# A change to a kernel

A Trainium2 kernel in Tile. Each change is traced through the code before it is run; then its result is given, and at the end why.

## The inputs

From the reference program:

~~~python
D_MODEL = 1024
BATCH = 1
SEQ = 256
DEPTH = 1
GRID_W = 64
CTX_LEN = 256
N_HEADS_M = 4
HEAD_DIM_M = 128
W_M = N_HEADS_M * HEAD_DIM_M
N_HEADS_H = 4
HEAD_DIM_H = 128
W_H = N_HEADS_H * HEAD_DIM_H
CONV_K = 3
CHUNK_M = 64
CHUNK_H = 32
N_EXPERTS = 32
TOP_K = 4
D_EXPERT = D_MODEL
SWIGLU_LIMIT = 7.0
SWIGLU_ALPHA = 1.702
MOE_BLOCK = 256
EPS = 1e-6
SPLIT_SIZES = (2 * W_M, W_M, W_M, W_H, W_H, W_H, 2 * W_H, D_MODEL, D_MODEL, 4 * N_HEADS_M)
SPLIT_POINTS = tuple(np.cumsum(SPLIT_SIZES)[:-1].tolist())
N_IN = int(sum(SPLIT_SIZES))
kernel_name = 'hybrid_mlstm_hgrn2_moe_dit'
_drawn_inputs = setup_inputs
def setup_inputs(seed: int = 0) -> dict:
    key = jax.random.key(seed)
    ks = jax.random.split(key, 32)
    nrm = jax.random.normal
    D, F, E, H = D_MODEL, D_EXPERT, N_EXPERTS, N_HEADS_M
    i_bias = 0.1 * nrm(ks[10], (DEPTH, 2, H))
    f_bias = 3.0 + 3.0 * jax.random.uniform(ks[11], (DEPTH, 2, H))
    b_in = jnp.concatenate([0.02 * nrm(ks[12], (DEPTH, N_IN - 4 * H)),
                            jnp.concatenate([i_bias, f_bias], axis=1).reshape(DEPTH, 4 * H)], axis=-1)
    return {
        'x': nrm(ks[0], (BATCH, SEQ, D)),
        'c': nrm(ks[1], (BATCH, D)),
        'ctx': nrm(ks[2], (BATCH, CTX_LEN, D)),
        'c_ctx': nrm(ks[3], (D,)),
        'w_ada': 0.5 * D ** -0.5 * nrm(ks[4], (DEPTH, D, 6 * D)),
        'b_ada': 0.02 * nrm(ks[5], (DEPTH, 6 * D)),
        'norm_mix_pre': 1.0 + 0.05 * nrm(ks[6], (DEPTH, D)),
        'norm_mix_post': 1.0 + 0.05 * nrm(ks[7], (DEPTH, D)),
        'norm_ffn_pre': 1.0 + 0.05 * nrm(ks[8], (DEPTH, D)),
        'norm_ffn_post': 1.0 + 0.05 * nrm(ks[9], (DEPTH, D)),
        'w_in': D ** -0.5 * nrm(ks[13], (DEPTH, D, N_IN)),
        'b_in': b_in,
        'conv_w': (CONV_K * CONV_K) ** -0.5 * nrm(ks[14], (DEPTH, CONV_K, CONV_K, 2 * W_M)),
        'lb_raw': 0.1 * nrm(ks[15], (DEPTH + 1, 2, W_H)),
        'm_norm': 1.0 + 0.05 * nrm(ks[16], (DEPTH, W_M)),
        'h_norm': 1.0 + 0.05 * nrm(ks[17], (DEPTH, W_H)),
        'w_pa': W_M ** -0.5 * nrm(ks[18], (DEPTH, W_M, D)),
        'w_pb': W_H ** -0.5 * nrm(ks[19], (DEPTH, W_H, D)),
        'w_out': D ** -0.5 * nrm(ks[20], (DEPTH, D, D)),
        'w_router': D ** -0.5 * nrm(ks[21], (DEPTH, D, E)),
        'b_router': 0.01 * nrm(ks[22], (DEPTH, E)),
        'w_gu': D ** -0.5 * nrm(ks[23], (DEPTH, E, D, 2 * F)),
        'b_gu': 0.02 * nrm(ks[24], (DEPTH, E, 2 * F)),
        'w_dn': F ** -0.5 * nrm(ks[25], (DEPTH, E, F, D)),
        'b_dn': 0.02 * nrm(ks[26], (DEPTH, E, D)),
    }
def setup_inputs(seed=0):
    import zlib
    import numpy as np
    out = dict(_drawn_inputs(seed))
    spreads = {}
    factors = {'norm_ffn_post': 3.786, 'lb_raw': 8.0, 'b_router': 4.083, 'b_gu': 8.0, 'b_dn': 8.0}
    for name, (base, spread) in spreads.items():
        noise = np.random.default_rng([zlib.crc32(name.encode()), seed]).standard_normal(out[name].shape)
        drawn = base * np.exp(spread * noise) if base else spread * noise
        out[name] = __import__('jax').numpy.asarray(drawn.astype(out[name].dtype))
    for name, factor in factors.items():
        out[name] = (out[name] * factor).astype(out[name].dtype)
    return out
~~~

## The kernel

This version passes the check below. Parts that the changes do not touch are left out, as marked.

~~~python
from contextlib import ExitStack
import concourse.bass as bass
import concourse.tile as tile
from concourse import mybir
from concourse._compat import with_exitstack
F32 = mybir.dt.float32
F32R = mybir.dt.float32r
BF = mybir.dt.bfloat16
I32 = mybir.dt.int32
U32 = mybir.dt.uint32
AF = mybir.ActivationFunctionType
OP = mybir.AluOpType
AX = mybir.AxisListType
PSUM = bass.MemoryType.PSUM
P = 128
D = 1024
KB = 8
T = 256
NTOK = 512
HM = 4
E = 32
CAP = 64
# ... lines 23 to 44 left out
        same = s // (2 * b) == t // (2 * b)
# ... lines 46 to 54 left out
def layer_kernel(ctx: ExitStack, tc, x, ctxt, w_ada, b_ada, n_mix_post, n_ffn_post, w_in, b_in, w_pa, w_pb, w_out,
                 w_router, b_router, w_gu, b_gu, w_dn, b_dn, consts, vecs, out, dbg=None):
# ... lines 57 to 60 left out
    w_gu, b_gu, w_dn, b_dn = w_gu[0], b_gu[0], w_dn[0], b_dn[0]
    def show(name, ap):
        if dbg is not None and name in dbg:
            nc.gpsimd.dma_start(dbg[name], ap)
    def pool(name, space=None, stack=ctx):
        kw = {} if space is None else {"space": space}
        return stack.enter_context(tc.tile_pool(name=name, bufs=1, reuse_waits="tile", **kw))
# ... lines 68 to 75 left out
    iot = cp.tile([P, CAP], F32, name="iot")
# ... lines 77 to 82 left out
    bgu = cp.tile([P, 512], F32, name="bgu")
# ... lines 84 to 91 left out
    g2n = keep.tile([P, D], F32, name="g2n")
    xr = keep.tile([P, 4 * D], F32, name="xr")
    x1, h2 = (xr[:, i * 2 * D:(i + 1) * 2 * D].rearrange("p (c d) -> p c d", c=2) for i in range(2))
    hmh = keep.tile([P, 4 * 512], F32, name="hmh")
    h_m, h_h = (hmh[:, i * D:(i + 1) * D].rearrange("p (c f) -> p c f", c=2) for i in range(2))
# ... lines 97 to 99 left out
    psm = pst.enter_context(tc.tile_pool(name="psm", bufs=1, space=PSUM, side="right", reuse_waits="tile"))
# ... lines 101 to 144 left out
    mrow = bgu
    def ada_cols(i):
        t = sp.tile([P, KB, 512], F32, name="aw", tag="aw", bufs=2)
        for h in range(2):
            nc.sync.dma_start(t[:, :, 256 * h:256 * h + 256], w_ada[:, D * h + 256 * i:D * h + 256 * i + 256]
# ... lines 150 to 161 left out
    def ada_load(c0, k):
        w = raw_tile()
        nc.sync.dma_start(w, w_ada[k * P:(k + 1) * P, c0:c0 + 2048])
        return w
    def ada_mm(bank, w, k):
        for j in range(4):
            nc.tensor.matmul(bank[32 * j:32 * j + 32, :], cs[:, k, :], w[:, 512 * j:512 * j + 512],
                             start=(k == 0), stop=(k == KB - 1), skip_group_check=True)
    banks = []
    def mm_bank():
        banks.append("mm" if len(banks) % 3 < 2 or ada_runs else "am")
        return pmm.tile([P, 512], F32, name="mm", tag=banks[-1], bufs=2 if banks[-1] == "mm" else 1)
    def half(w_, k0, nk, c0, n):
        def load(w=None):
            w = raw_tile() if w is None else w
            nc.sync.dma_start(w.rearrange("p (k f) -> p k f", f=n),
                              w_[k0 * P:(k0 + nk) * P, c0:c0 + n].rearrange("(k p) f -> p k f", p=P))
# ... lines 179 to 214 left out
    def rstd_begin(dst, src, n):
# ... lines 216 to 218 left out
        nc.scalar.activation(dst, src, AF.Ln, bias=eps, scale=1.0 / n)
# ... lines 220 to 242 left out
    def normalised(toks, r):
        sl = ss[:, 2 * r:2 * r + 2]
        with after(sqs[-2:]):
            ex = rstd_of(sl, sl, D)
# ... lines 247 to 260 left out
    def modulate(r, ks=range(KB)):
# ... lines 262 to 266 left out
        for g, pair in enumerate(pairs):
            for k in pair:
                nc.vector.tensor_scalar(xh[:, k, sl], xs[:, k], scc[:, r, k:k + 1], shc[:, r, k:k + 1], op0=OP.mult,
                                        op1=OP.add)
                last_xs[:] = [nc.scalar.activation(xs[:, k], xs[:, k], AF.Identity, scale=scc[:, r, k:k + 1],
                                                   bias=shc[:, r, k:k + 1])]
# ... lines 273 to 275 left out
    def win(c0):
        return half(w_in, 0, KB, c0, 256)
# ... lines 278 to 286 left out
    def ada_a(i):
        bank = psm.tile([P, 512], F32, name="ada", tag="O", bufs=1)
        for s in range(2):
            for j in range(4):
                nc.tensor.matmul(bank[32 * j:32 * j + 32, :], cs[:, 2 * j + s, :], ada_w[i][:, 2 * j + s],
                                 start=(s == 0), stop=(s == 1), skip_group_check=True)
        nc.vector.tensor_copy(mrow, bank)
    def ada_b(i, between=lambda: None):
# ... lines 295 to 299 left out
        col = lambda c0: cols[:, c0 + 2 * i:c0 + 2 * i + 2][:, None, :].to_broadcast([P, 2, 2])
# ... lines 301 to 306 left out
    def first_mm(u, i):
        for k in (2 * i, 2 * i + 1):
            for j in range(2):
                cs_ = slice(j * P, (j + 1) * P)
                for n, (a, b) in enumerate(((0, 0), (0, 1), (1, 0))):
                    nc.tensor.matmul(fb[u][:, j * T:(j + 1) * T], fw[u][1 + a][:, k, cs_], (xh, xl)[b][:, k, 0:T],
                                     start=(k + j + n == 0), stop=(k == KB - 1 and n == 2), skip_group_check=True)
# ... lines 314 to 321 left out
    with tc.manual_schedule():
# ... lines 323 to 330 left out
        ctmp = xr[:, 0:3 * D].rearrange("p (c d) -> p c d", c=3)
# ... lines 332 to 403 left out
    def ev_hq(j):
        def ev(b):
            nc.scalar.activation(hqT[:, j], b[:, 0:T], AF.Identity, bias=bi(HQ + j * P))
# ... lines 407 to 414 left out
    def ev_hf(r):
        def ev(b):
            if r % 4 < 2:
                sig.append(nc.scalar.activation(lf[r], b, AF.Sigmoid, bias=bi(HF + r * P)))
                sig.append(nc.scalar.activation(kk[r], b, AF.Sigmoid, bias=nb[:, r:r + 1], scale=-1.0))
            else:
                nc.scalar.activation(lf[r], b, AF.Identity, bias=bi(HF + r * P))
        return ev
    def ev_hi(cc):
        def ev(b, i):
            nc.vector.tensor_add(hi_sb[:, 2 * i:2 * i + 2, cc * 256:(cc + 1) * 256], b.rearrange("p (c f) -> p c f", c=2),
                                 bvi[:, 1:2, cc * 256:(cc + 1) * 256].to_broadcast([P, 2, 256]))
        return ev
    def log_f(r):
        nc.scalar.activation(lf[r], lf[r], AF.Ln, scale=olb[:, r:r + 1], bias=lb[:, r:r + 1])
# ... lines 430 to 440 left out
    def hgrn_head(h):
# ... lines 442 to 446 left out
        G = hq_.tile([P, 2, T], F32, name="G", tag="G_", bufs=1)
        nc.gpsimd.memset(G[:, 0, T - 1:T], 0.0)
        nc.gpsimd.memset(G[:, 1, 0:1], 0.0)
        one = cons1[:, 0:T - 1]
        nc.vector.tensor_tensor_scan(G[:, 0, 0:T - 1][:, ::-1], one, lf[rl[0]][:, T + 1:NTOK][:, ::-1], 0.0, OP.mult, OP.add)
        nc.vector.tensor_tensor_scan(G[:, 1, 1:T], one, lf[rl[1]][:, T:NTOK - 1], 0.0, OP.mult, OP.add)
        hexp.append(nc.scalar.activation(G, G, AF.Exp))
        for d in range(2):
            nc.gpsimd.tensor_tensor(G[:, d], G[:, d], kk[rl[d]][:, T:NTOK], op=OP.mult)
# ... lines 456 to 461 left out
        for d in range(2):
            qh, kh = (1, 0) if d == 0 else (0, 1)
            for li, B in enumerate(LEVELS):
# ... lines 465 to 468 left out
                ref = ref.to_broadcast([P, n, B])
# ... lines 470 to 472 left out
            first, last = (0, 1) if d == 0 else (1, 0)
# ... lines 474 to 476 left out
            hexp.append(nc.scalar.activation(Y[:, d, 2], A[:, d, last * P:(last + 1) * P], AF.Exp, bias=end))
            hexp.append(nc.scalar.activation(Y[:, d, 3], A[:, d, first * P:(first + 1) * P], AF.Exp, scale=-1.0, bias=end))
            nc.gpsimd.tensor_tensor(Y[:, d, 0:2], Y[:, d, 0:2], q2, op=OP.mult)
            nc.gpsimd.tensor_tensor(Y[:, d, 2], Y[:, d, 2], q2[:, last], op=OP.mult)
# ... lines 481 to 493 left out
        for d in range(2):
            for ch in range(2):
                nc.tensor.transpose(tr[:, d, ch], G[:, d, ch * P:(ch + 1) * P], ident)
# ... lines 497 to 508 left out
        for ch in range(2):
# ... lines 510 to 521 left out
        for ch in range(2):
# ... lines 523 to 539 left out
        for ch in range(2):
# ... lines 541 to 547 left out
    def ev_conv(blk, with_ctx):
        wcol = lambda t: cols2[:, CONV + 8 * t + blk:CONV + 8 * t + blk + 1]
        def ev(b):
            im, ci = img[blk % 4], cim[blk % 2]
            nc.scalar.activation(im[:, 1:5, 1:65], b[:, 0:T].rearrange("p (r w) -> p r w", w=64), AF.Identity,
                                 bias=bi(blk * P))
            if with_ctx:
                nc.scalar.activation(ci[:, 1:257], b[:, T:NTOK], AF.Identity, bias=bi(blk * P))
# ... lines 556 to 576 left out
    def mlstm_pool():
# ... lines 578 to 580 left out
        M["one"] = one1[0:R36].to_broadcast([R36, NTOK])
# ... lines 582 to 584 left out
    def gates():
# ... lines 586 to 607 left out
        nc.scalar.activation(ga_, ga_, AF.Ln, bias=1.0)
# ... lines 609 to 620 left out
        for d in range(2):
            nc.sync.dma_start(dr[d], ga_[32 * d:32 * d + 4, T * (1 - d):T * (2 - d)])
            nc.sync.dma_start(M["nm"][:, d], bass.AP(tensor=dr.tensor, offset=dr.offset + D * d, ap=[[0, P], [1, D]])
# ... lines 624 to 630 left out
    def silu_qk():
# ... lines 632 to 635 left out
        for h in range(HM):
            for a, n, sc in ((qT[:, h], T, float(P) ** -0.5), (kT[:, h], NTOK, None)):
# ... lines 638 to 640 left out
                if sc is None:
                    nc.vector.tensor_mul(a, a, g)
                else:
                    nc.vector.scalar_tensor_tensor(a, a, sc, g, op0=OP.mult, op1=OP.mult)
# ... lines 645 to 657 left out
    def mlstm_head(h):
# ... lines 659 to 661 left out
        for ch in range(2):
            nc.tensor.matmul(sA[:, ch], kT[:, h, T + ch * P:T + (ch + 1) * P], qT[:, h], start=True, stop=True)
        for ch in range(2):
# ... lines 665 to 667 left out
        for d in range(2):
            nc.vector.tensor_tensor(nx[:, d, 0:3:2], nm[:, d].rearrange("p (c t) -> p c t", c=2),
                                    cmask[:, d:d + 1].to_broadcast([P, 2, P]), op=OP.add)
            nc.vector.tensor_copy(nx[:, d, 1], nm[:, d, (1 - d) * P:(2 - d) * P])
        yield
        W = []
        for d in range(2):
            wt = mp.tile([P, 7, P], F32, name="wt", tag=f"wt{d}", bufs=1)
            for ch in range(2):
                exps.append(nc.scalar.activation(wt[:, 2 * ch:2 * ch + 2], nm[:, d].rearrange("p (c t) -> p c t", c=2),
                                                 AF.Exp, bias=g_col(d, 0, True, ch, h)))
            lo, hi = ((4, 6), (6, 7)) if d == 0 else ((4, 5), (5, 7))
            for ch, (a, z) in enumerate((lo, hi)):
                exps.append(nc.scalar.activation(wt[:, a:z], nx[:, d, a - 4:z - 4], AF.Exp, bias=g_col(d, 0, False, ch, h)))
# ... lines 682 to 689 left out
            W.append(wt)
        yield
        for tch in range(2):
            o = psm.tile([P, 2, P + 1], F32, name="mo_", tag="O", bufs=1)
            for d in range(2):
                wt = W[d]
# ... lines 696 to 715 left out
    def late_pool():
# ... lines 717 to 723 left out
        L["ga"], L["gb"] = (xr[:, i * 2 * D:(i + 1) * 2 * D].rearrange("p (k t) -> p k t", t=T) for i in range(2))
        L["g1n"] = lp.tile([P, D], F32, name="g1n")
# ... lines 726 to 740 left out
    def router_columns():
        t = psm.tile([P, 4, P], F32, name="s2t", tag="tr", bufs=1)
        ji = lambda a: a.rearrange("p (j i) -> p j i", j=2)
        for hf, rows_, dst in ((0, slice(64, 128, 32), s2c), (1, slice(0, 64, 32), a2c)):
            for i in range(4):
                nc.tensor.transpose(t[:, i], block_of(ada_sb[:, hf], i), ident)
            nc.vector.tensor_copy(ji(dst), t[:, :, rows_].rearrange("p i j -> p j i"))
        nc.vector.scalar_tensor_tensor(a2c, a2c, 1.0, cols[:, N_FFN:N_FFN + KB], op0=OP.add, op1=OP.mult)
        b = psm.tile([P, E], F32, name="sbp", tag="tr", bufs=1)
        for k in range(KB):
            nc.tensor.matmul(b, s2c[:, k:k + 1].to_broadcast([P, P]), wr_sb[:, k], start=(k == 0), stop=(k == KB - 1))
        nc.vector.tensor_add(br_sb, br_sb, b)
        nc.vector.tensor_tensor(wr_sb, wr_sb, a2c[:, :, None].to_broadcast([P, KB, E]), op=OP.mult)
    def ada_rows():
# ... lines 755 to 758 left out
        for i, dst, vec in ((0, L["g1n"], n_mix_post[0]), (3, g2n, n_ffn_post[0])):
            nc.sync.dma_start(dst, bass.AP(tensor=dr.tensor, offset=dr.offset + 1024 * i, ap=[[0, P], [1, D]]))
            nrm = M["mp"].tile([P, D], F32, name="nrm", tag="wt1")
            nc.sync.dma_start(nrm, bcast_rows(vec, D))
            nc.vector.tensor_mul(dst, dst, nrm)
    def ev_gate(n, c0, blk):
        def ev(b):
            nc.scalar.activation(L[n][:, blk], b[:, 0:T], AF.Identity, bias=bi(c0 + blk * P))
        return ev
    units = []
    def unit(load, run, before=None, after_=None):
# ... lines 770 to 839 left out
    for c0, n, cnt_ in ((HG, "hg", 2), (MO, "mo", 2), (GA, "ga", 4), (GB, "gb", 4)):
        for cc in range(cnt_):
            unit(win(c0 + 256 * cc), blocks_T(T, ev_gate(n, c0, 2 * cc), ev_gate(n, c0, 2 * cc + 1)),
# ... lines 843 to 848 left out
    def small_loads():
# ... lines 850 to 855 left out
        for dst, c0 in ((tri, C_TRI), (idb, C_ID), (iot, C_IOT), (ecol, C_ROW)):
            nc.gpsimd.tensor_copy(dst, tmp[:, c0:c0 + dst.shape[-1]])
        nc.sync.dma_start(wr_sb.rearrange("p (i j) e -> p i j e", j=4), w_router.rearrange("(i p j) e -> p i j e", p=P, j=4))
        nc.sync.dma_start(br_sb, bcast_rows(b_router, E))
        nc.sync.dma_start(bgu, b_gu.rearrange("e (j f) -> (e j) f", f=512))
# ... lines 861 to 881 left out
    hq_ = hg2.enter_context(tc.tile_pool(name="hq_", bufs=1, side="right", reuse_waits="tile"))
# ... lines 883 to 894 left out
    wr1 = wr2 = None
# ... lines 896 to 899 left out
    turn = [(e + E // 2) % E for e in range(E)]
    HV = 12
    HD = 3
    EH = turn[HV]
    def chunk(dtype=F32):
        n_chunk[0] += 1
        i = order[(n_chunk[0] - 1) % len(order)]
        return (wr1 if i < 3 else wr2 if i < 8 else fxh).tile([P, 4096], dtype, name="wc", tag=f"c{i}")
    def rows_of(w, e, r0, n):
        return w[e, r0:r0 + n, :] if type(e) is int else w[bass.ds(e, 1), r0:r0 + n, :].rearrange("o r f -> (o r) f")
    def load_gu(e, i, fill=True):
        t = chunk().rearrange("p (k f) -> p k f", k=2)
        rows_ = rows_of(w_gu, e, 512 * (i // 2), 512).rearrange("(p k) f -> p k f", k=4)[:, 2 * (i % 2):2 * (i % 2) + 2]
        part = lambda j, n=1: nc.sync.dma_start(t[:, j:j + n], rows_[:, j:j + n])
        if fill:
            part(0, 2)
        return t if fill else (t, part)
    def load_dn(e, i, n=4, blocks=False):
        t = chunk().rearrange("p (k f) -> p k f", k=4)
        rows_ = rows_of(w_dn, e, 512 * i, 512).rearrange("(k p) f -> p k f" if blocks else "(p k) f -> p k f", k=4)
        for j in range(0, 4, n):
            nc.sync.dma_start(t[:, j:j + n], rows_[:, j:j + n])
# ... lines 922 to 925 left out
    def first_gu(i, j):
        if len(gu_first) <= i:
            first_loads[i] = load_gu(turn[0], i, False)
# ... lines 929 to 940 left out
                (21, 1): ((first_merge, 0),),
                (22, 0): ((first_gu, 2, 1),),
                (22, 1): ((first_merge, 1),)}
    for i, u in enumerate(units[1:], 1):
        ada_runs[:] = [0] if (i, 0) in rest_at or (i, 1) in rest_at else []
        if u[2]:
            u[2]()
        cur, nxt = nxt, prep(units[i + 1] if i + 1 < len(units) else (lambda: mraw[0],))
        for j, blk in enumerate(u[1](*cur)):
            blk()
            for _ in range(rest_at.get((i, j), 0)):
                next(rest)
            if len(convs) > 2 or i > 0 and convs:
                with after(mods[-1:]):
                    convs.pop(0)()
            step(2 if work and len(work) <= 2 or i > 11 else 1)
            for f, *args in load_at.get((i, j), ()):
                if not gu_first:
                    step(100)
                    M["stack"].close()
                    vps.close()
                    fps.close()
                    wr1 = pool("wr1", stack=moe)
                    rl = pool("rl", stack=moe)
                    hb0, hb2 = (rl.tile([P, 2, D], BF, name=n) for n in ("hb0", "hb2"))
                f(*args)
        if u[3]:
            u[3]()
        if i == 1:
            with after(sig[-1:] + tps[-1:]):
                bounds()
        if i == 2:
            small_loads()
    step(100)
    wout = [half(w_out, 0, KB, 256 * i, 256) for i in range(4)]
    mcur = nxt
    gga, ggb = L["ga"], L["gb"]
    aT = [(L["aT"][:, 0, i], L["aT"][:, 1, i]) for i in range(2)]
    hand = tc.manual_schedule()
    hand.__enter__()
    yh, yl = (xl.rearrange("p k t -> p (k t)")[:, i * 2 * D:(i + 1) * 2 * D].rearrange("p (k t) -> p k t", t=T)
              for i in range(2))
    wo = [None] * 4
    def split_out(q_, hl_, eng, w):
        nc.scalar.copy(hl_[0], w)
        eng.tensor_tensor(hl_[1], w, hl_[0].bitcast(F32), op=OP.subtract)
# ... lines 987 to 997 stand in the diff
        for blk in blks:
            low_part(blk)
    def load_out(q_, t):
        nc.sync.dma_start(t.rearrange("p (k f) -> p k f", k=KB),
                          w_out[:, 256 * q_:256 * q_ + 256].rearrange("(k p) f -> p k f", p=P))
    for n_ in range(4):
        q_, i = divmod(n_, 2)
        if n_ < 3:
            mnxt = prep(((lambda: mraw[1], merges[2], lambda: hmh)[n_],))
        else:
            split_out(0, split_tiles(), nc.vector, w0)
        if n_ == 0:
            for j in range(2):
                nc.scalar.activation(ggb[:, 4 * j:4 * j + 4], ggb[:, 4 * j:4 * j + 4], AF.Sigmoid)
            nc.scalar.preload_act_table_set("natural_log_exp_and_others")
        elif n_ == 1:
            merges[3](hmh)
        elif n_ == 2:
            w0 = wout[0]()
            load_out(2, L["moh"].rearrange("p a k t -> p (a k t)"))
            load_part(0)
            w1 = wout[1]()
            load_part(1)
            load_out(3, hmh)
            parts_of(blks)
        wh_, wl_ = [a.rearrange("p (k f) -> p k f", k=HM) for a in mcur]
        g = (gga, ggb)[i]
        blks = [slice(4 * q_ + 2 * j2, 4 * q_ + 2 * j2 + 2) for j2 in range(2)]
        for j2, blk in enumerate(blks):
            b = mm_bank()
            for j in range(2):
                cs_ = slice((2 * j2 + j) * P, (2 * j2 + j + 1) * P)
                mm3(b[:, j * T:(j + 1) * T], [(wh_[:, k, cs_], wl_[:, k, cs_]) for k in range(HM)],
                    [(aT[i][0][:, k], aT[i][1][:, k]) for k in range(HM)], 0)
            nc.vector.tensor_mul(g[:, blk], b.rearrange("p (j t) -> p j t", t=T), g[:, blk])
            if i:
                nc.vector.tensor_add(gga[:, blk], gga[:, blk], ggb[:, blk])
        mcur = mnxt
    parts_of(blks)
    split_out(1, split_tiles(), nc.vector, w1)
    nc.sync.dma_start(x1, x.rearrange("(t p) d -> p t d", p=P))
    a = L["aT"].rearrange("p i a k t -> p (i a k t)")
    split_out(2, [a[:, 0:2048], a[:, 2048:4096]], nc.vector, L["moh"].rearrange("p a k t -> p (a k t)"))
    split_out(3, split_tiles(), nc.gpsimd, hmh)
    halves_ = [slice(512 * hf, 512 * hf + 512) for hf in range(2)]
    ybuf = L["moh"].rearrange("p a k t -> p (a k t)").rearrange("p (c d) -> p c d", c=2)
# ... lines 1044 to 1049 left out
    def terms(ch, q_, part, ks):
# ... lines 1051 to 1054 left out
        for k in ks:
            nc.tensor.matmul(b[:, (q_ % 2) * 256:(q_ % 2) * 256 + 256], (yh, yl)[l][:, k, toks_[ch]], wo[q_][r][:, k],
                             start=(part == 0 and k == 0), stop=(part == 2 and k == KB - 1), skip_group_check=True)
    def leave(ch, hf, between=lambda: None):
# ... lines 1059 to 1063 left out
    def first_norm(ch):
        r1 = yss[:, ch:ch + 1]
        nc.vector.tensor_add(r1, ys2[:, ch, 0:1], ys2[:, ch, 1:2])
        return rstd_begin(r1, r1, D)
# ... lines 1068 to 1070 left out
    def second_norm(ch):
        r2 = yss[:, 2 + ch:3 + ch]
        nc.vector.tensor_add(r2, xs2[:, ch, 0:1], xs2[:, ch, 1:2])
        return rstd_begin(r2, r2, D)
# ... lines 1075 to 1078 left out
        for ch in range(2):
            terms(ch, 0, part, six)
    for ch in range(2):
# ... lines 1082 to 1084 left out
        for ch in range(2):
# ... lines 1086 to 1093 left out
        for part in range(3):
            terms(1, q_, part, range(KB))
    end1()
    for hf in range(2):
        residual(0, hf)
        squares(0, hf)
    end2 = second_norm(0)
    xT = [[hmh[:, g * 512:(g + 1) * 512].rearrange("p (k t) -> p k t", t=P) for g in range(2)] for ch in range(2)]
    trT = ada_sb[:, 1, 0:2 * P]
    lsum = ada_sb[:, 1, 256:320].rearrange("p (c e) -> p c e", c=2)
    lg = rl.tile([P, 2, E], F32, name="lg")
    top = rl.tile([P, 2, 8], F32, name="top")
    idx = rl.tile([P, 2, 8], U32, name="idx")
    idf = rl.tile([P, 2, 8], F32, name="idf")
    mbf = rl.tile([P, 2, E], BF, name="mbf")
    R = rl.tile([P, 2, E], F32, name="R")
    cnt = rl.tile([P, E], I32, name="cnt")
    cmax = rl.tile([P, 1], I32, name="cmax")
    eq = hmh[:, 1792:2048].rearrange("p (c j e) -> p c j e", c=2, j=4)
    oh0 = hmh[:, 1024:1088].bitcast(BF).rearrange("p (c s) -> p c s", c=2)
    hb = [hb0, hb1, hb2]
    big = hmh[:, 1152:1216].rearrange("p (c e) -> p c e", c=2)
    lgs = [None, None]
    def turned(ch, g):
        tr = psm.tile([P, 4, P], F32, name="trr", tag="A", bufs=2)
        for k in range(4):
            nc.tensor.transpose(tr[:, k], block_of(x1[:, ch], 4 * g + k), ident)
        return tr
    def logits(ch):
        lT = psm.tile([P, P], F32, name="lT", tag="O", bufs=1)
        for g in range(2):
            for k in range(4):
                nc.tensor.matmul(lT[32 * k:32 * k + 32], wr_sb[:, 4 * g + k], xT[ch][g][:, k], start=(g == 0),
                                 stop=(g == 1), skip_group_check=True)
        return lT
    def logits_back(ch, lT):
        l_sb = trT[:, ch * P:(ch + 1) * P]
        nc.scalar.copy(l_sb, lT)
        lgs[ch] = psm.tile([P, 4, E], F32, name="lgs", tag="tr", bufs=1)
        nc.tensor.transpose(lgs[ch].rearrange("p k e -> p (k e)"), l_sb, ident)
    def select(ch):
        nc.vector.tensor_reduce(lsum[:, ch], lgs[ch].rearrange("p k e -> p e k"), AX.X, OP.add)
        nc.vector.scalar_tensor_tensor(lg[:, ch], lsum[:, ch], yss[:, 2 + ch:3 + ch], br_sb, op0=OP.mult, op1=OP.add)
        nc.vector.max(top[:, ch], lg[:, ch])
        nc.vector.max_index(idx[:, ch], top[:, ch], lg[:, ch])
        nc.vector.tensor_copy(idf[:, ch], idx[:, ch])
        nc.vector.tensor_tensor(eq[:, ch], ecol[:, None, :].to_broadcast([P, 4, E]),
# ... lines 1141 to 1158 stand in the diff
        nc.vector.tensor_scalar(oh0[:, ch], iot, R[:, ch, turn[0]:turn[0] + 1], None, op0=OP.is_equal)
    paired = lambda a, ch, hf: a[:, ch, halves_[hf]].rearrange("p (q j) -> p j q", j=4)
    blocks4 = lambda a, ch, hf: a[:, ch, halves_[hf]].rearrange("p (j q) -> p j q", j=4)
    def part(i, ch, hf, eng=nc.scalar):
        d, h, x_, r2 = blocks4(hb[i], ch, hf), paired(h2, ch, hf), paired(x1, ch, hf), yss[:, 2 + ch:3 + ch]
        if i == 2:
            eng.tensor_tensor(d, h, blocks4(hb1, ch, hf), op=OP.subtract)
        elif i == 1:
            nc.scalar.copy(d, h)
        else:
            nc.scalar.activation(d, x_, AF.Identity, scale=r2)
    def rest(ch, hf, eng):
        h, x_, r2, h0 = paired(h2, ch, hf), paired(x1, ch, hf), yss[:, 2 + ch:3 + ch], blocks4(hb0, ch, hf)
        if eng is nc.vector:
            eng.scalar_tensor_tensor(h, x_, r2, h0, op0=OP.mult, op1=OP.subtract)
        else:
            eng.tensor_scalar(h, x_, r2, None, op0=OP.mult)
            eng.tensor_tensor(h, h, h0, op=OP.subtract)
    def first_tokens(ch):
        for i in range(3):
            for k in range(KB):
                nc.tensor.matmul(xp[:, k], hb[i][:, ch, k * P:(k + 1) * P], oh0[:, ch],
                                 start=(ch == 0 and i == 0 and k == 0), stop=(ch == 1 and i == 2), skip_group_check=True)
    def modulated(xg, xp):
        for k in range(KB):
            nc.scalar.activation(xg[:, k], xp[:, k], AF.Identity, scale=a2c[:, k:k + 1], bias=s2c[:, k:k + 1])
    t00, t01 = turned(0, 0), turned(0, 1)
    end2()
    end1 = leave(1, 1, lambda: first_norm(1))
    pmm_.close()
    pb = pool("pb", PSUM, moe)
    nc.scalar.copy(xT[0][0], t00)
    nc.scalar.copy(xT[0][1], t01)
    part(0, 0, 0)
    rest(0, 0, nc.gpsimd)
    lT = logits(0)
    end1()
    residual(1, 0)
    squares(1, 0)
    t10 = turned(1, 0)
    logits_back(0, lT)
    residual(1, 1)
    squares(1, 1)
    t11 = turned(1, 1)
    nc.vector.tensor_copy(xT[1][0], t10)
    end2 = second_norm(1)
    nc.scalar.copy(xT[1][1], t11)
# ... lines 1206 to 1212 left out
    xp = px.tile([P, KB, CAP], F32, name="xp", tag="xp")
    nc.tensor.matmul(rk[:, 0], tri, mbf[:, 0], start=True, stop=True)
    banks = biases(turn[0], sel=ident)
# ... lines 1216 to 1234 left out
    for ch in range(2):
        nc.vector.tensor_scalar(oh1[:, ch], iot, R[:, ch, turn[1]:turn[1] + 1], None, op0=OP.is_equal)
# ... lines 1237 to 1239 left out
    for ch in range(2):
# ... lines 1241 to 1247 left out
    rt = mo = rpool("rt", moe)
# ... lines 1249 to 1262 left out
    early = slice(turn[0], turn[0] + HD)
# ... lines 1264 to 1274 left out
    def exchanged(dst, src):
        nc.vector.tensor_tensor(t2, src, mk[:, None, :].to_broadcast([P, 2, E]), op=OP.mult)
        nc.vector.tensor_reduce(mf, t2, AX.X, OP.add)
        nc.vector.tensor_tensor(t2, src, nk[:, None, :].to_broadcast([P, 2, E]), op=OP.mult)
        for ch in range(2):
            nc.vector.scalar_tensor_tensor(dst[:, ch, 0:E], mk, src[:, ch, EH:EH + 1], t2[:, ch], op0=OP.mult, op1=OP.add)
        nc.vector.tensor_copy(dst[:, :, EH], mf)
        nc.vector.tensor_scalar(dst[:, :, E], mf, -float(CAP) if dst is Rv else 0.0, None, op0=OP.add)
    exchanged(Rv, R)
    nc.vector.tensor_scalar(mk64, mk, float(CAP), float(CAP), op0=OP.mult, op1=OP.add)
# ... lines 1285 to 1288 left out
    for ch in range(2):
# ... lines 1290 to 1292 left out
    m4 = mk[:, :, None].to_broadcast([P, E, 4])
    nc.vector.tensor_tensor(t4, id4, m4, op=OP.mult)
    nc.vector.tensor_reduce(im, t4.rearrange("p e j -> p j e"), AX.X, OP.add)
    nc.vector.tensor_tensor(pk4, id4, nk[:, :, None].to_broadcast([P, E, 4]), op=OP.mult)
    nc.vector.tensor_tensor(t4, id4[:, EH:EH + 1].to_broadcast([P, E, 4]), m4, op=OP.mult)
# ... lines 1298 to 1300 left out
    for ch in range(2):
        nc.scalar.activation(tw[:, ch], top[:, ch, 0:4], AF.Exp, bias=tsm[:, ch:ch + 1])
    nc.vector.tensor_reduce(tsm, tw, AX.X, OP.add)
    nc.vector.reciprocal(tsm, tsm)
    for ch in range(2):
        nc.vector.tensor_scalar(tw[:, ch], tw[:, ch], tsm[:, ch:ch + 1], None, op0=OP.mult)
    nc.vector.tensor_tensor(eq, eq, tw[:, :, :, None].to_broadcast(shape), op=OP.mult)
# ... lines 1308 to 1312 left out
    pm = moe.enter_context(tc.tile_pool(name="pm", bufs=1, space=PSUM, side="right", reuse_waits="tile"))
# ... lines 1314 to 1316 left out
    def weights_T():
        wtp = pm.tile([P, T], F32, name="wtp", tag="sc", bufs=2)
        for ch in range(2):
            nc.tensor.transpose(wtp[:, ch * P:(ch + 1) * P], wT4[:, ch].rearrange("p j e -> p (j e)"), ident)
        nc.vector.tensor_copy(wT, wtp)
    def bias_mm(q_, bank):
        b = bank.rearrange("p (c f) -> p c f", c=2)
        ps_ = slice(32 * q_, 32 * q_ + 32)
        for ch in range(2):
# ... lines 1326 to 1330 left out
    def load_gus(e, last=False):
        gu = []
        while len(gu) < 4:
            t, part_ = load_gu(e, len(gu), False)
            if last:
# ... lines 1336 to 1339 left out
            gu.append(t)
        return gu
    def load_dns(e, last=False):
        return [load_dn(e, i, 1 if last and i else 4) for i in range(2)]
    def selection(col, n=CAP, R=Rv):
        oh = mo.tile([P, 2, n], BF, name="oh", tag="oh", bufs=2)
        for ch in range(2):
            nc.vector.tensor_scalar(oh[:, ch], iot[:, 0:n], R[:, ch, col:col + 1], None, op0=OP.is_equal)
        return oh
    def gather(oh, n=CAP, at=0):
        xp = px.tile([P, KB, n], F32, name="xp", tag="xp")
        for k in range(KB):
            i = 0
            for ch in range(2):
                for part in hb:
                    nc.tensor.matmul(xp[:, k], part[:, ch, k * P:(k + 1) * P], oh[:, ch], start=(i == 0), stop=(i == 5))
                    i += 1
        if n < CAP:
            xg = scr[3][:, 0:KB * n].rearrange("p (k c) -> p k c", k=KB)
        else:
            xg = hm4[at % 2].rearrange("p (k c) -> p k c", k=KB)
        modulated(xg, xp)
        return xg
    def slots(oh, n=CAP):
        op_ = pm.tile([P, T], BF, name="op_", tag="ot")
        for ch in range(2):
            for g in range(P // n):
                nc.tensor.transpose(op_[n * g:n * g + n, ch * P:(ch + 1) * P], oh[:, ch], idb)
        ohT = mo.tile([P, T], F32R, name="ohT", tag=f"ohT{n}", bufs=2 if n == CAP else 1)
        nc.vector.tensor_copy(ohT, op_)
        return ohT
    def products(banks, gu, xg, ks, n=CAP):
        G = P // n
        W = D // G
        for k in ks:
            rows_ = gu[k // 2][k % 2] if type(gu[k // 2]) is list else gu[k // 2][:, k % 2]
            for u in range(2):
                for g in range(G):
                    c0 = D * u + W * g
                    nc.tensor.matmul(banks[u][n * g:n * g + n, :], xg[:, k], rows_[:, c0:c0 + W],
                                     start=False, stop=(k == KB - 1), skip_group_check=True)
    def gated(banks, n=CAP, last=False):
        W = D * n // P
        g, u, s = [a[:, 0:W] for a in scr[0:3]]
        cut = (lambda a, i: a.rearrange("p (q j) -> p q j", j=4)[:, :, 2 * i:2 * i + 2]) if last else lambda a, i: a
        for i in range(1 + last):
            g_, s_ = cut(g, i), cut(s, i)
            nc.vector.tensor_scalar(g_, cut(banks[0], i), 7.0, None, op0=OP.min)
            nc.scalar.activation(s_, g_, AF.Sigmoid, scale=1.702)
        for i in range(1 + last):
            g_, u_, s_ = cut(g, i), cut(u, i), cut(s, i)
            nc.vector.tensor_scalar(u_, cut(banks[1], i), 7.0, -7.0, op0=OP.min, op1=OP.max)
            nc.vector.scalar_tensor_tensor(u_, u_, 1.0, g_, op0=OP.add, op1=OP.mult)
            nc.vector.tensor_mul(u_, u_, s_)
        return u
    def act_steps(u, n=CAP, parts=2):
        G = P // n
        J = KB // G
        aT_ = hm4[2][:, 0:J * P].rearrange("p (j g c) -> p j g c", j=J, g=G)
        tp = pm.tile([P, J, G, n], F32, name="tpa", tag="tpa")
        for i in range(parts):
            js = range(i * J // parts, (i + 1) * J // parts)
            for j in js:
                u_ = u[:, j::4] if n == CAP else u[:, j * P:(j + 1) * P]
                nc.tensor.transpose(tp[:, j].rearrange("p g c -> p (g c)"), u_, ident)
            js = slice(js[0], js[-1] + 1)
            nc.scalar.activation(aT_[:, js], tp[:, js], AF.Identity)
            yield aT_
    def act_T(u, n=CAP):
        return next(act_steps(u, n, 1))
    ys = [mo.tile([P, 512], F32R, name=f"ys{i}") for i in range(2)]
    def two_parts(b):
        nc.scalar.copy(ys[0], b)
        nc.vector.tensor_sub(ys[1], b, ys[0].bitcast(F32))
    def down(dn, aT_, tag="dn"):
        b = pb.tile([P, 512], F32, name="dnl", tag=tag)
        for g in range(2):
            for j in range(4):
                for hf in range(2):
                    nc.tensor.matmul(b[64 * hf:64 * hf + 64, :], aT_[:, j, g], dn[g][:, j, hf * 512:hf * 512 + 512],
                                     start=(g == 0 and j == 0), stop=(g == 1 and j == 3), skip_group_check=True)
        return b
    def scatter(col, ohT, ch, first=False):
        s = [pm.tile([P, 512], F32, name="sc", tag="sc", bufs=2) for hf in range(2)]
        for i in range(2):
            for hf in range(2):
                ps_ = slice(64 * hf, 64 * hf + 64)
                nc.tensor.matmul(s[hf], ohT[ps_, ch * P:(ch + 1) * P], ys[i][ps_], start=(i == 0), stop=(i == 1))
        for hf in range(2):
            dst = acc[:, ch, hf * 512:hf * 512 + 512]
            if first:
                nc.vector.tensor_scalar(dst, s[hf], wv[:, ch, col:col + 1], None, op0=OP.mult)
            else:
                nc.vector.scalar_tensor_tensor(dst, s[hf], wv[:, ch, col:col + 1], dst, op0=OP.mult, op1=OP.add)
    def more_slots(e, gu, dn, first):
        n = 32
        if first:
            nc.vector.tensor_scalar(R[:, :, e], R[:, :, e], -float(first), None, op0=OP.add)
        oh = selection(e, n, R)
        xg, ohT = gather(oh, n), slots(oh, n)
        banks = biases(e, n, ident)
        products(banks, gu, xg, range(KB), n)
        aT_ = act_T(gated(banks, n), n)
        for hf in range(2):
            b = pb.tile([P, 512], F32, name="dn", tag="dn")
            for j in range(2):
                for g in range(4):
                    i = 2 * g + j
                    nc.tensor.matmul(b[n * g:n * g + n, :], aT_[:, j, g], dn[i // 4][:, i % 4, hf * 512:hf * 512 + 512],
                                     start=(j == 0), stop=(j == 1), skip_group_check=True)
            two_parts(b)
            for ch in range(2):
                s = pm.tile([P, 512], F32, name="sc", tag="sc", bufs=2)
                for i in range(2):
                    nc.tensor.matmul(s, ohT[:, ch * P:(ch + 1) * P], ys[i], start=(i == 0), stop=(i == 1))
                dst = acc[:, ch, hf * 512:hf * 512 + 512]
                nc.vector.scalar_tensor_tensor(dst, s, wsel[:, ch, e:e + 1], dst, op0=OP.mult, op1=OP.add)
    def scatter_last(e, b, ohT, ys):
        estack.append(exp_table([nc.scalar.copy(ys[0], b)]))
        nc.vector.tensor_sub(ys[1], b, ys[0].bitcast(F32))
        for ch in range(2):
            for hf in range(2):
                ps_ = slice(64 * hf, 64 * hf + 64)
                p_, t = ((pm, "sc"), (pm, "sc"), (pb, "pu"), (pb, "dn"))[2 * ch + hf]
                s = p_.tile([P, 512], F32, name="sc", tag=t, bufs=1 + (t == "sc"))
                for i in range(2):
                    nc.tensor.matmul(s, ohT[ps_, ch * P:(ch + 1) * P], ys[i][ps_], start=(i == 0), stop=(i == 1))
                dst = acc[:, ch, hf * 512:hf * 512 + 512]
                nc.vector.scalar_tensor_tensor(dst, s, wv[:, ch, e:e + 1], dst, op0=OP.mult, op1=OP.add)
                nc.scalar.activation(s, dst, AF.Square, accum_out=yss[:, 2 * ch + hf:2 * ch + hf + 1])
                if ch == 0:
                    nc.gpsimd.tensor_tensor(scr[hf], dst, g2n[:, hf * 512:hf * 512 + 512], op=OP.mult)
        for hf in range(2):
            hs_ = slice(512 * hf, 512 * hf + 512)
            nc.vector.scalar_tensor_tensor(scr[2 + hf], acc[:, 1, hs_], 1.0, g2n[:, hs_], op0=OP.mult, op1=OP.mult)
    def count(src, engines=mybir.ALL_ENGINES):
# ... lines 1476 to 1483 stand in the diff
            first_dn.append(load_dn(turn[0], len(first_dn)))
        else:
            nc.sync.dma_start(gu_first[3][what], w_gu[turn[0], 514 + what:1024:4, :])
    loaded = [(gu_first, first_dn), (gu_second, load_dns(turn[1]))]
    visits = [(e, e) for e in turn]
    visits.insert(HV + 1, (EH, E))
    NV = len(visits)
    prev = None
    xgs, ohs, ohTs = {0: xg}, {1: oh1}, {0: ohT}
    for n, (e, col) in enumerate(visits):
        final = n == NV - 1
        if n >= 2 and col < E:
            number = e if n < HD else nc.values_load(emi[0:1, e:e + 1], engines=[mybir.EngineType.SP], min_val=0, max_val=E - 1)
            loaded.append((load_gus(number, final), load_dns(number, final)))
        elif n >= 2:
            loaded.append(loaded[-1])
        gu, dn = loaded[n]
        if final:
            most = nc.values_load(cmax[0:1, 0:1], min_val=-2 * CAP, max_val=T)
        if n == NE:
            nc.gpsimd.tensor_copy(wT4, wsel.unsqueeze(2).to_broadcast([P, 2, 4, E]))
            for q_ in range(4):
# ... lines 1506 to 1534 stand in the diff
                pass
            for q_ in range(2):
                sum_bias(2 + q_, spare[q_])
            y = down(dn, aT_, "pg")
            break
        if n + 2 < NV:
            xgs[n + 2] = gather(ohs[n + 2], at=n + 2)
        prev = (col, dn, u)
    hand.__exit__(None, None, None)
    y_slot = chunk(F32R)
    ys_last = [y_slot[:, i * 512:i * 512 + 512] for i in range(2)]
    order = [order[n % NR] for n in range(6 * E, 6 * E + NR - 3)]
    with tc.If(most > 0):
        for e in turn:
            with tc.If(nc.values_load(cnt[0:1, e:e + 1], min_val=0, max_val=T) > 0):
                gu, dn = [load_gu(e, i) for i in range(4)], [load_dn(e, i, blocks=True) for i in range(2)]
                for i in range((T - CAP) // 32):
                    more_slots(e, gu, dn, 32 if i else 0)
    scatter_last(turn[-1], y, ohTs[NV - 1], ys_last)
    with tc.manual_schedule():
        ends = []
        for ch in range(2):
            r = yss[:, 4 + ch:5 + ch]
            nc.vector.tensor_add(r, yss[:, 2 * ch:2 * ch + 1], yss[:, 2 * ch + 1:2 * ch + 2])
            ends.append(rstd_begin(r, r, D))
        for ch in range(2):
            ends[ch]()
            for hf in range(2):
                hs_ = slice(512 * hf, 512 * hf + 512)
                nc.vector.scalar_tensor_tensor(x1[:, ch, hs_], scr[2 * ch + hf], yss[:, 4 + ch:5 + ch], x1[:, ch, hs_],
                                               op0=OP.mult, op1=OP.add)
                nc.sync.dma_start(out[ch * P:(ch + 1) * P, hs_], x1[:, ch, hs_])
    estack.pop().close()
    moe.close()
_INS = ["x", "ctx", "w_ada", "b_ada", "norm_mix_post", "norm_ffn_post", "w_in", "b_in", "w_pa", "w_pb", "w_out", "w_router",
        "b_router", "w_gu", "b_gu", "w_dn", "b_dn"]
_OUTS = [((1, 256, 1024), "float32")]
def _arrays(inputs):
    import numpy as np
    a = {n: np.ascontiguousarray(inputs[n]) for n in _INS}
    a["consts"] = _constants()
    rows = lambda *ns: np.concatenate([np.asarray(inputs[n]).reshape(-1)[:MG if n == "b_in" else None].reshape(-1, P) for n in ns])
    v = np.zeros((P, 3 * P + 2), np.float32)
    v[:108, 0:P] = rows("b_ada", "norm_mix_pre", "b_in")
    v[108:116, 0:P] = np.asarray(inputs["norm_ffn_pre"]).reshape(2, P, 4).transpose(0, 2, 1).reshape(8, P)
    v[:112, P:2 * P] = rows("conv_w", "lb_raw", "m_norm", "h_norm", "c", "c_ctx")
# ... lines 1581 to 1586 left out
def kernel(**inputs):
# ... lines 1588 to 1593 left out
    arrays, args = {}, []
    for name, a in _arrays(inputs).items():
        arrays[f"in_{name}_dram"] = a
        args.append(nc.dram_tensor(f"in_{name}_dram", a.shape, _mybir.dt.from_np(a.dtype), kind="ExternalInput").ap())
    for i, (shape, dtype) in enumerate(_OUTS):
        dt = _mybir.dt.from_np(_np.dtype(dtype))
        args.append(nc.dram_tensor(f"out_{i}_dram", shape, dt, kind="ExternalOutput").ap())
    with _tile.TileContext(nc) as tc:
        layer_kernel(tc, *args)
    r = _run(nc, [arrays], core_ids=[0])
    return r.results[0]["out_0_dram"]
~~~

## The check

Each version is built for the chip and then run in the instruction-level simulator with its race detector on. The run must end, and the outputs must be finite and agree with the reference within bounds. A version can fail by a data race, a semaphore race, a deadlock, NaN or inf, wrong values, a read of memory that it has not written, or a refusal by the build. The simulator fills memory that was never written with NaN and refuses most reads of bytes that still belong to an earlier tile. Tile gives a tile its slot at its first write; tiles of one tag take their slots in the order in which the code first writes them, while other ready work may be reordered; a deadlock over slots is found when the kernel is built. The race detector takes semaphore waits and drains, with what follows from them, as order. Queue order serves between TensorE's matmuls and transposes, except in the row-tile case below; on another engine it does not order a compute instruction's write after an earlier compute instruction's read, whatever the distance. It also counts as data races, when nothing orders them, two engines on one PSUM bank and 32-partition quadrant, reads included; two matmuls from different row tiles of one tiling mode into one bank and quadrant; and two Pool instructions in which different Q7 cores both read or both write the same 16 partitions, the cores being counted from each operand's start partition. A wait on an engine's compute instruction covers its earlier compute instructions. Most reads of SBUF or PSUM bytes last written under another tensor's name are refused, padding included.

## Change 1, to the kernel above

~~~diff
--- before.py
+++ after.py
@@ -987,11 +987,8 @@
         wo[q_] = [a.rearrange("p (k f) -> p k f", k=KB) for a in hl_]
     def low_part(blk):
         nc.vector.tensor_sub(yl[:, blk], gga[:, blk], yh[:, blk].bitcast(F32))
-    t = chunk().rearrange("p (k f) -> p k f", k=4)
-    first_dn = [t]
-    def load_part(j, t=t):
-        rows_ = rows_of(w_dn, turn[0], 0, 512).rearrange("(p k) f -> p k f", k=4)
-        nc.sync.dma_start(t[:, 2 * j:2 * j + 2], rows_[:, 2 * j:2 * j + 2])
+    t, load_part = load_gu(turn[1], 0, False)
+    gu_second = [t]
     def parts_of(blks):
         for blk in blks:
             nc.scalar.copy(yh[:, blk], gga[:, blk])
@@ -1141,18 +1138,19 @@
                                 idf[:, ch, 0:4, None].to_broadcast([P, 4, E]), op=OP.is_equal)
         with nc.allow_low_precision("sums of at most one 1"):
             nc.vector.tensor_reduce(mbf[:, ch], eq[:, ch].rearrange("p j e -> p e j"), AX.X, OP.add)
-    def biases(e, n=CAP, sel=None):
+    def bias(u, e, n=CAP, sel=None):
         G = P // n
         W = D // G
-        banks = [p_.tile([P, 512], F32, name=t, tag=t, bufs=1 + (t == "sc"))[:, 0:W]
-                 for p_, t in (((pb, "pg"), (pb, "pu")) if n == CAP else ((pb, "dn"), (pm, "sc")))]
+        p_, t = (((pb, "pg"), (pb, "pu")) if n == CAP else ((pb, "dn"), (pm, "sc")))[u]
+        bank = p_.tile([P, 512], F32, name=t, tag=t, bufs=1 + (t == "sc"))[:, 0:W]
         sel = pk if sel is None else sel
-        for u in range(2):
-            for g in range(G):
-                j, c0 = divmod(D * u + W * g, 512)
-                nc.tensor.matmul(banks[u][n * g:n * g + n, :], sel[:, 4 * e + j:4 * e + j + 1].to_broadcast([P, n]),
-                                 bgu[:, c0:c0 + W], start=True, stop=False, skip_group_check=True)
-        return banks
+        for g in range(G):
+            j, c0 = divmod(D * u + W * g, 512)
+            nc.tensor.matmul(bank[n * g:n * g + n, :], sel[:, 4 * e + j:4 * e + j + 1].to_broadcast([P, n]),
+                             bgu[:, c0:c0 + W], start=True, stop=False, skip_group_check=True)
+        return bank
+    def biases(*args, **kw):
+        return [bias(u, *args, **kw) for u in range(2)]
     def token_slots(ch):
         nc.vector.tensor_scalar(big[:, ch], mbf[:, ch], -BIG, BIG, op0=OP.mult, op1=OP.add)
         nc.vector.tensor_add(R[:, ch], rk[:, ch], big[:, ch])
@@ -1476,8 +1474,8 @@
         return nc.values_load(src, engines=engines, min_val=0, max_val=T + CAP)
     ohT = slots(oh0)
     gu_first.append([scr_, xr[:, 2 * D:4 * D]])
-    gu_second = []
-    for what in ("down", "second", 0, "second", "second", 1, "second"):
+    first_dn = []
+    for what in ("second", "second", 0, "second", "down", "down", 1):
         if what == "second":
             gu_second.append(load_gu(turn[1], len(gu_second)))
         elif what == "down":
@@ -1506,29 +1504,40 @@
                 nc.gpsimd.dma_start(bdn[32 * q_:32 * q_ + 32], b_dn[:, 256 * q_:256 * q_ + 256])
         if prev:
             pcol, pdn, pu = prev
+            banks = [bias(0, e)]
             aT_ = act_T(pu)
-            banks = biases(e)
+            banks.append(bias(1, e))
             if n == NV - 5:
                 weights_T()
             if NV - 4 <= n < NV - 2:
                 sum_bias(n % 2, bias_mm(n % 2, pm.tile([P, 512], F32, name="b", tag="sc", bufs=2)))
+            if n > 1:
+                two_parts(down(pdn, aT_))
+        if n + 2 < NV and n < 2:
+            ohs[n + 2] = selection(visits[n + 2][1])
+        if n > 1:
+            products(banks, gu, xgs[n], range(0, 2))
+            scatter(pcol, ohTs[n - 1], 0)
+            if n + 2 < NV:
+                ohs[n + 2] = selection(visits[n + 2][1])
+            products(banks, gu, xgs[n], range(2, 3))
+            scatter(pcol, ohTs[n - 1], 1)
+            if n < NV - 1:
+                ohTs[n + 1] = slots(ohs[n + 1])
+            products(banks, gu, xgs[n], range(3, KB))
+        else:
+            products(banks, gu, xgs[n], range(0, 4))
+            if n == 0:
+                xgs[1] = gather(ohs[1], at=1)
+            products(banks, gu, xgs[n], range(4, KB))
+            if n == 0:
+                ohTs[1] = slots(ohs[1])
+        u = gated(banks, last=final)
+        if n == 1:
             two_parts(down(pdn, aT_))
-        products(banks, gu, xgs[n], range(0, 2))
-        if prev:
-            scatter(pcol, ohTs[n - 1], 0, n == 1)
-        if n + 2 < NV:
-            ohs[n + 2] = selection(visits[n + 2][1])
-        products(banks, gu, xgs[n], range(2, 3))
-        if prev:
-            scatter(pcol, ohTs[n - 1], 1, n == 1)
-        if n == 0:
-            xgs[1] = gather(ohs[1], at=1)
-        if 0 < n < NV - 1:
-            ohTs[n + 1] = slots(ohs[n + 1])
-        products(banks, gu, xgs[n], range(3, KB))
-        if n == 0:
-            ohTs[1] = slots(ohs[1])
-        u = gated(banks, last=final)
+            for ch in range(2):
+                scatter(pcol, ohTs[0], ch, True)
+            ohTs[2] = slots(ohs[2])
         if final:
             spare = [bias_mm(2 + q_, p_.tile([P, 512], F32, name="b", tag=t)) for q_, (p_, t) in enumerate(((px, "xp"), (pb, "dn")))]
             for aT_ in act_steps(u):
~~~

### Trace

1. Hunks in order.
(a) Near line 990 the early chunk becomes `load_gu(turn[1], 0, False)` and `gu_second = [t]`, where `first_dn = [t]` stood. This is the same `chunk()` call, so the same tag.
(b) `biases` is split into `bias(u, ...)`, one bank each, and a wrapper. It touches tags "pg", "pu", "dn" and "sc".
(c) `first_dn = []`, and the load list becomes `("second", "second", 0, "second", "down", "down", 1)`. It touches chunk tags, `scr_` and `xr[:, 2D:4D]`.
(d) The visit loop has `bias(0, e)` before `act_T` and `bias(1, e)` after it. At n = 1 `down`, `scatter` and `slots` move behind `gated`. At n = 0 and 1 the selection moves to the front and the products split at 4. It touches "oh", "ohT64", "xp", "dn", "sc", `hm4[2]`, `ys` and `acc`.

2. Is the early chunk fully written? With `fill=False`, `load_gu` returns `(t, part)`, and `part = lambda j, n=1: nc.sync.dma_start(t[:, j:j + n], rows_[:, j:j + n])`. The tile is viewed `[P, 2, 2048]`. `load_part(0)` writes j = 0 and `load_part(1)` writes j = 1, so 2 of 2 parts are filled. The lambda binds `load_gu`'s own locals, so the later `def part(i, ch, hf...)` does not disturb it. `turn[1]` is 17, a plain int, so `rows_of` indexes directly. Both calls stand in the `n_ == 2` branch, after the definition.

3. Are `gu_second` and `first_dn` complete and in order? The list holds three "second" entries: `len(gu_second)` is 1, 2, 3, which gives four tiles with i = 0..3. It holds two "down" entries with i = 0, 1, through `load_dn(turn[0], len(first_dn))`. `load_dn` with `blocks=False` uses `"(p k) f -> p k f"` on rows 512*i, which for i = 0 is what the old hand-written load put there. Its return line is among those left out, but `load_dns` builds its lists from that same return. `loaded = [(gu_first, first_dn), (gu_second, load_dns(turn[1]))]` follows the loop and sees full lists.

4. Does the chunk ring still recycle safely? The tile count before the visits is unchanged: three `first_gu` chunks (the fourth entry is `[scr_, xr...]`), then 1 + 3 + 2, then 2, which is 11. Chunk numbers now are: 1–3 gu_first, 4–7 gu_second, 8–9 first_dn, 10–11 dn of visit 1. Visit 2 takes 12–17 and visit 3 takes 18–23. NR is not printed. With a ring of 11, visit 2 reuses 1–6, whose readers are the products of n = 0 and n = 1. Visit 3 reuses 7–12: gu_second[3] (products, n = 1), first_dn (`down`, end of n = 1), dn of visit 1 (`down`, n = 2), and the first gate chunk of visit 2 (n = 2). Every reader is written in the code before the reusing load. A larger ring only pushes reuse later. The late `down(pdn, aT_)` of n = 1 is thus served by the new load order rather than hurt by it.

5. Could the SP queue block? Entry 1, the load into `gu_first[3][1]`, now stands behind the ninth chunk; before, it stood ahead of it. Products at n = 0 with k = 7 need entry 1. For a cycle, chunk 9's slot would have to be freed by something that needs entry 1. Inside a manual schedule such a reader would have to come from visit 0 or later, which means chunk 9 would share a slot with one of 1–8. The count of 11 pre-visit chunks is the same as in the working version. No cycle is visible.

6. Is the split `bias` legal and lazy? `pm` is bound only after `banks = biases(turn[0], sel=ident)`. The expression `((pb, "pg"), (pb, "pu")) if n == CAP else ((pb, "dn"), (pm, "sc"))` still evaluates only the chosen branch, and n = CAP there. `bias(u, *args)` maps `biases(e, n, ident)` to e, n, sel correctly. Per u the g-loop gives the same `divmod(D * u + W * g, 512)`: for CAP, W = 512 and j = 2u + g, c0 = 0.

7. Accumulation groups: at n ≥ 1 the PE issues bias(0) into "pg", four transposes into "tpa", then bias(1) into "pu", then the products with `start=False`. The Trainium skill's PSUM page says a `first_mm` clears bits in its own bank and written quadrants. The transposes go to another tile, so another bank, and "pg" keeps its bits. The two halves g = 0, 1 sit on partitions 0–63 and 64–127, which are separate quadrants.

8. Does "pg" get overwritten early? Its last reader is `gated` of the visit before, on VectorE, which is written earlier in the code. Tile makes the PE wait. The same holds for "pu".

9. Trip n = 0: `prev` is None and `banks` come from before the loop. `ohs[2] = selection(...)` takes the first "oh" slot. Products 0–3, then `gather(ohs[1], at=1)` into `hm4[1]`, products 4–7, then `ohTs[1] = slots(ohs[1])`. `gated` writes `scr` after k = 6 has read `scr_`. Then `xgs[2] = gather(ohs[2])` writes `hm4[0]`, which the products of visit 0 have finished with. Nothing is read before it exists.

10. Trip n = 1: bias(0, e), `act_T(u0)` fills `hm4[2]`, bias(1, e), then `ohs[3]` takes the second "oh" slot. Products run over k = 0..7 on `xgs[1]`. Does `gated` destroy what `down` needs? It writes `scr[0:3]`, including the `scr[1]` that holds u0, but `act_T` has already transposed u0, and that WAR is tracked by tile. `aT_` stays in `hm4[2]`; between `act_T` and `down` the printed lines write only `scr`, `ohs[3]` and PSUM. `down` reads `first_dn` and `two_parts` fills `ys`. Then `scatter(pcol, ohTs[0], ch, True)` runs for ch 0, 1.

11. Is `acc` initialised before it is added to? The `True` calls cover both `ch` and both `hf` at n = 1. The first call without `first` is at n = 2, later in the code and on the same tile. The order of accumulation is unchanged.

12. "ohT64" slots with bufs=2: ohTs[0] slot 0, ohTs[1] slot 1. At n = 1 `ohTs[2] = slots(ohs[2])` takes slot 0, after both scatters read ohTs[0]. At n = 2 ohTs[3] takes slot 1, after `scatter(pcol, ohTs[1], 1)`. Slots free in order.

13. "oh" slots with bufs=2: ohs[4] at n = 2 reuses ohs[2]'s slot. Its readers are the gather at n = 0 and `slots` at the end of n = 1, both earlier. ohs[5] at n = 3 reuses ohs[3], whose `slots` stands in n = 2. The guards `n < 2` and `n > 1` give each selection exactly one site.

14. Row tiles: scatter's K = 64 matmuls use partitions 0–63 for `s[0]` and 64–127 for `s[1]`, which are different banks. The "sc" slots are reused only after the VectorE reader of the previous tile. The later position at n = 1 changes no pairing.

15. A middle trip (n ≥ 2) matches the old sequence, except for the split bias and for `ohs[n + 2]` still coming between the two scatters. In the last trip, n + 2 < NV and n < NV - 1 are both false, so neither selection nor slots run. ohTs[NV - 1] was made at n = NV - 2. `y = down(dn, aT_, "pg")` reuses "pg" after `gated` read it.

16. Weighing: no fault is found. The riskiest new access is the delayed `down(pdn, aT_)` at n = 1, which holds `hm4[2]` and `first_dn` across the products. It is closed by `act_T` of n = 2 and `load_gus` of n ≥ 2 coming after it. What remains open is the ring length and unseen lines. The forecast is a pass.

Verdict before the run: it passes the check (chance of passing: 90 in 100).

### Result

The version passed the check. It also gave the right result on a Trainium2 chip.

## Why change 1 passed

A near version deadlocked:

~~~text
DeadlockException: Deadlock detected!
Tile ohT_4803 (needed by I-4804, InstTensorCopy from kernel.py::1367) is waiting for a slot of tag 'ohT64' of pool 'rt' (bufs=2); all of that tag's slots are held by ohT_4588, ohT_4703.
Tile wc_5093 (needed by I-5094, InstDMACopy from kernel.py::913) is waiting for a slot of tag 'c0' of pool 'wr1' (bufs=1); all of that tag's slots are held by wc_4602.
If the tiles on a line above must be live at the same time, raise bufs= for their tag or give some of them another tag.
  line 1611, in kernel: with _tile.TileContext(nc) as tc:
~~~

From that version to this one:

~~~diff
--- before.py
+++ after.py
@@ -1530,6 +1530,4 @@
             if n == 0:
                 xgs[1] = gather(ohs[1], at=1)
-            else:
-                ohTs[n + 1] = slots(ohs[n + 1])
             products(banks, gu, xgs[n], range(4, KB))
             if n == 0:
@@ -1540,4 +1538,5 @@
             for ch in range(2):
                 scatter(pcol, ohTs[0], ch, True)
+            ohTs[2] = slots(ohs[2])
         if final:
             spare = [bias_mm(2 + q_, p_.tile([P, 512], F32, name="b", tag=t)) for q_, (p_, t) in enumerate(((px, "xp"), (pb, "dn")))]
~~~

The place most easily broken is the `ohT64` tag, since `slots` sets `bufs=2 if n == CAP`. Change 1 moves the n = 1 scatter behind `gated`, so `ohTs[0]` stays live through all of visit 1's products, while `ohTs[1]` is held for n = 2. In this hand-ordered code a third tile may not be first written ahead of VectorE work that `scatter(pcol, ohTs[0], ch, True)` needs. The line `ohTs[2] = slots(ohs[2])` stands right after that loop and keeps it right.

The near version called `ohTs[n + 1] = slots(ohs[n + 1])` between the two product groups at n = 1, ahead of that scatter. Its message fits: `ohT_4803` waits while `ohT_4588` and `ohT_4703`, likely `ohTs[0]` and `ohTs[1]`, hold both slots. The reader that would free the first is written later. The rule, that tiles of one tag take slots in code order at their first write, comes from the check's description; the message shows it applied.

The `c0` line is likely a knock-on. By id spacing, `wc_4602` is likely the first down chunk of visit 1, read by `down` at n = 2, beyond the blocked point; `wc_5093` is a later gate load.

The trace in hindsight. Step 12 decided it: it counted two slots and placed `ohTs[2]` "after both scatters read ohTs[0]", which is the exact difference from the deadlocking version.

Step 16's choice of riskiest access, the delayed `down(pdn, aT_)`, passed over the place where the near version failed, though step 12 had already closed that place.

Steps 4 and 5 rested on an unprinted ring length. The ids in the message do not fix it. Step 9 relied on the unprinted buffer of the first `xg`, and step 3 on the unprinted return of `load_dn`. The pass settles these doubts for this version in the simulator, and the chip run gave the right result.

To carry over. When a consumer is moved later in a hand-ordered Tile loop, recount the live tiles of every tag it reads, and check that the first write of the tile that next needs its slot does not stand, on its engine, ahead of work that the moved consumer waits for.
